# A change to a kernel

A Trainium2 kernel in Tile. Each change is traced through the code before it is run; then its result is given, and at the end why.

## The inputs

From the reference program:

~~~python
D_MODEL = 1024
BATCH = 1
SEQ = 256
DEPTH = 2
HEAD_DIM = 64
RWKV_HEADS = 8
RWKV_DIM = RWKV_HEADS * HEAD_DIM
DECAY_LORA = 64
ICLR_LORA = 64
GATE_LORA = 128
GA_Q_HEADS = 8
GA_KV_HEADS = 2
WA_Q_HEADS = 8
WA_KV_HEADS = 2
WINDOW = 128
BLOCK = 128
GRID_W = 64
ROPE_THETA = 10000.0
D_FF = 2816
N_BRANCH = 3
NORM_EPS = 1e-6
LNX_EPS = HEAD_DIM * 1e-5
NEG_INF = -1e30
RWKV_SPLITS = (RWKV_DIM, RWKV_DIM, RWKV_DIM, DECAY_LORA, DECAY_LORA, ICLR_LORA, ICLR_LORA, GATE_LORA)
RWKV_COLS = 3 * RWKV_DIM + 2 * DECAY_LORA + 2 * ICLR_LORA + GATE_LORA
GA_COLS = (GA_Q_HEADS + 2 * GA_KV_HEADS) * HEAD_DIM
WA_COLS = (WA_Q_HEADS + 2 * WA_KV_HEADS) * HEAD_DIM
GATE_COLS = N_BRANCH * D_MODEL
IN_COLS = RWKV_COLS + GA_COLS + WA_COLS + GATE_COLS
kernel_name = 'hybrid_rwkv7_axial_gqa_swa_macaron'
~~~

The reference program's inputs, by name, type and shape:

~~~text
x: float32 [1, 256, 1024]
ffn1_norm: float32 [2, 1024]
ffn1_w_up: float32 [2, 1024, 5632]
ffn1_w_down: float32 [2, 2816, 1024]
mix_norm: float32 [2, 1024]
w_in: float32 [2, 1024, 6528]
rwkv_mu: float32 [2, 1920]
rwkv_w0: float32 [2, 2, 512]
rwkv_w2: float32 [2, 2, 64, 512]
rwkv_a0: float32 [2, 2, 512]
rwkv_a2: float32 [2, 2, 64, 512]
rwkv_g2: float32 [2, 128, 512]
rwkv_k_k: float32 [2, 512]
rwkv_k_a: float32 [2, 512]
rwkv_r_k: float32 [2, 8, 64]
rwkv_lnx_g: float32 [2, 512]
rwkv_lnx_b: float32 [2, 512]
ga_q_norm: float32 [2, 64]
ga_k_norm: float32 [2, 64]
wa_sink: float32 [2, 8]
w_o_rwkv: float32 [2, 512, 1024]
w_o_ga: float32 [2, 512, 1024]
w_o_wa: float32 [2, 512, 1024]
w_out: float32 [2, 1024, 1024]
ffn2_norm: float32 [2, 1024]
ffn2_w_up: float32 [2, 1024, 5632]
ffn2_w_down: float32 [2, 2816, 1024]
final_norm: float32 [1024]
~~~

## The kernel

This version passes the check below. Parts that the changes do not touch are left out, as marked.

~~~python
from contextlib import ExitStack
import numpy as np
import concourse.bass as bass
import concourse.tile as tile
from concourse import mybir
F32 = mybir.dt.float32
F32R = mybir.dt.float32r
AF = mybir.ActivationFunctionType
ALU = mybir.AluOpType
AX = mybir.AxisListType
PSUM = bass.MemoryType.PSUM
D = 1024
S = 256
DFF = 2816
EPS = 1e-6
NRAW, NHI, NLO = 4, 4, 4
class Net:
    def __init__(self, ctx, tc, a, out):
        self.tc, self.nc, self.a, self.out = tc, tc.nc, a, out
        nc = tc.nc
        self.base = ctx.enter_context(tc.tile_pool(name="base", bufs=1))
        self.wp = ctx.enter_context(tc.tile_pool(name="wp", bufs=1))
        self.ps = ctx.enter_context(tc.tile_pool(name="ps", bufs=4, space=PSUM))
        b = self.base
        self.x = b.tile([128, 2, D], F32, name="x_res")
        self.hT = [b.tile([128, 8, S], F32R, name=f"hT{i}") for i in range(2)]
        self.ident = b.tile([128, 128], F32, name="ident")
        self.mhalf = b.tile([128, 16], F32, name="mhalf")
        nc.gpsimd.memset(self.mhalf, -0.5)
        self.first = True
    def load_x(self):
        nc, a = self.nc, self.a
        for t in range(2):
            for j in range(2):
                nc.sync.dma_start(out=self.x[:, t, 512 * j:512 * j + 512],
                                  in_=a["x"][0, 128 * t:128 * t + 128, 512 * j:512 * j + 512])
        nc.sync.dma_start(out=self.ident, in_=a["c_ident"])
    def unit(self, *srcs, lo_engine=None):
        nc = self.nc
        raw = self.wp.tile([128, 1024], F32, name="w_raw", tag="w_raw", bufs=NRAW)
# ... lines 41 to 51 left out
        hi = self.wp.tile([128, 1024], F32R, name="w_hi", tag="w_hi", bufs=NHI)
        lo = self.wp.tile([128, 1024], F32R, name="w_lo", tag="w_lo", bufs=NLO)
# ... lines 54 to 56 left out
    def mm3(self, out, xT, k, ts, wu, ws, start, stop):
        mm = self.nc.tensor.matmul
        xh, xl = xT[0][:, k, ts], xT[1][:, k, ts]
        wh, wl = wu[0][:, ws], wu[1][:, ws]
        mm(out, xh, wh, start=start, stop=False)
        mm(out, xh, wl, start=False, stop=False)
        mm(out, xl, wh, start=False, stop=stop)
    def acc(self, shape, name):
        return self.ps.tile(shape, F32, name=name, tag="acc", bufs=4)
    def bank(self, shape, name):
        return self.ps.tile(shape, F32, name=name, tag="aux", bufs=4)
    def split_T(self, src, n, dst, k0, ts, scale=1.0):
        nc = self.nc
        for j in range(0, n, 4):
            m = min(4, n - j)
            p = self.bank([128, 512], "tp")
            for i in range(m):
                nc.tensor.transpose(p[:, 128 * i:128 * i + 128], src[:, 128 * (j + i):128 * (j + i) + 128], self.ident)
            pv = p[:, :128 * m].rearrange("p (k t) -> p k t", k=m)
            self.split(pv, dst[0][:, k0 + j:k0 + j + m, ts], dst[1][:, k0 + j:k0 + j + m, ts], scale)
    def split(self, pv, hi, lo, scale=1.0):
        nc = self.nc
        nc.scalar.activation(hi, pv, AF.Copy, scale=scale)
        if scale == 1.0:
            nc.vector.tensor_tensor(lo, pv, hi.bitcast(F32), ALU.subtract)
        else:
            nc.vector.scalar_tensor_tensor(lo, pv, scale, hi.bitcast(F32), ALU.mult, ALU.subtract)
    def gain(self, src, alloc):
        t = alloc()
        self.nc.sync.dma_start(out=t[:, 0:D], in_=src.unsqueeze(0).to_broadcast([128, D]))
        return t
    def normed(self, t, g):
        nc = self.nc
        h = g[:, D * (t + 1):D * (t + 2)]
        ss = self.wp.tile([128, 1], F32, name="ss", tag="ss", bufs=2)
        rs = self.wp.tile([128, 1], F32, name="rs", tag="rs", bufs=2)
        nc.scalar.activation(h, self.x[:, t, :], AF.Square, accum_out=ss)
        nc.gpsimd.tensor_scalar(ss, ss, 1.0 / D, EPS, ALU.mult, ALU.add)
        nc.gpsimd.tensor_tensor(rs, ss, self.mhalf[:, 0:1], ALU.pow)
        nc.vector.scalar_tensor_tensor(h, self.x[:, t, :], rs, g[:, 0:D], ALU.mult, ALU.mult)
        return h
    def norm_T(self, t, g):
        self.split_T(self.normed(t, g), 8, self.hT, 0, slice(128 * t, 128 * t + 128))
    def store(self, t, g):
        self.nc.sync.dma_start(out=self.out[0, 128 * t:128 * t + 128, :], in_=self.normed(t, g))
    def follow(self, nxt, alloc):
        g = self.gain(nxt, alloc)
        last = len(nxt.shape) == 1 and nxt is self.a["final_norm"]
        return (lambda t: self.store(t, g)) if last else (lambda t: self.norm_T(t, g))
    def down(self, yT, w, nk, scale, then, tail=4):
        nc = self.nc
        acc = [[self.acc([128, 512], f"dn{t}{h}") for h in range(2)] for t in range(2)]
        held = []
# ... lines 110 to 124 left out
    def ffn(self, l, which, nxt, head=None):
        nc, a, tc = self.nc, self.a, self.tc
        wu, wd = a[f"{which}_w_up"][l], a[f"{which}_w_down"][l]
        with tc.tile_pool(name="ffn", bufs=1) as fp:
            sgv = [[fp.tile([128, 512], F32, name=f"{n}{i}") for i in range(3)] for n in ("sg", "av")]
            aT = [fp.tile([128, 22, S], F32R, name=f"aT{i}") for i in range(2)]
            alloc = lambda: fp.tile([128, 3 * D], F32, name="gh")
# ... lines 132 to 135 left out
            for g in range(6):
                ng = 512 if g < 5 else 256
                def one(kind, first):
                    res = [self.acc([128, 512], f"up{kind}{t}") for t in range(2)]
                    units = []
# ... lines 141 to 165 left out
                for t in range(2):
                    sg, av = sgv[0][(2 * g + t) % 3], sgv[1][(2 * g + t) % 3]
                    nc.scalar.activation(sg[:, :ng], gate[t][:, gs], AF.Silu)
                    nc.vector.tensor_tensor(av[:, :ng], sg[:, :ng], up[t][:, us], ALU.mult)
                    self.split_T(av, ng // 128, aT, 4 * g, slice(128 * t, 128 * t + 128))
            self.down(aT, wd, 22, 0.5, self.follow(nxt, alloc))
KAP = float(np.exp(-0.5))
R_MU, R_W0, R_A0, R_KK, R_KA, R_RK, R_LG, R_LB, R_N = 0, 15, 23, 31, 35, 39, 43, 47, 51
PARTS = [("rwkv_mu", 15), ("rwkv_w0", 8), ("rwkv_a0", 8), ("rwkv_k_k", 4), ("rwkv_k_a", 4), ("rwkv_r_k", 4), ("rwkv_lnx_g", 4), ("rwkv_lnx_b", 4)]
QKV0, GATE0 = 1920, 3456
def load_consts(n):
    nc, a, b = n.nc, n.a, n.base
    n.mask = b.tile([128, 128], F32, name="mask")
    n.eye2 = b.tile([128, 64], F32, name="eye2")
    n.bones = b.tile([128, 128], F32, name="bones")
    n.hsel = b.tile([128, 2], F32, name="hsel")
    n.scanm = b.tile([128, 520], F32, name="scanm")
    for t, nm in ((n.mask, "c_mask"), (n.eye2, "c_eye2"), (n.bones, "c_bones"), (n.hsel, "c_hsel"), (n.scanm, "c_scan")):
        nc.scalar.dma_start(out=t, in_=a[nm])
class Mixer:
    def __init__(self, n, l, mp):
        self.n, self.l, self.mp, self.nc, self.a = n, l, mp, n.nc, n.a
    def t(self, shape, name, tag=None, bufs=1, dt=F32):
        return self.mp.tile(shape, dt, name=name, tag=tag or name, bufs=bufs)
    def params(self):
        nc, l, a, n = self.nc, self.l, self.a, self.n
        rows = self.t([R_N, 128], "prow", tag="LR")
        r = 0
        for nm, k in PARTS:
            src = a[nm][l]
            if len(src.shape) == 2:
                src = src.rearrange("h c -> (h c)")
            nc.scalar.dma_start(out=rows[r:r + k, :], in_=src.rearrange("(n p) -> n p", p=128))
            r += k
        pp = n.bank([128, 512], "parp")
        nc.tensor.transpose(pp[:, :R_N], rows, n.ident[:R_N, :R_N])
        par = self.t([128, R_N], "par")
        nc.vector.tensor_copy(par, pp[:, :R_N])
        self.par = par
        self.c1 = self.t([128, 15], "c1")
        self.c2 = self.t([128, 15], "c2")
        self.wa0h = self.t([128, 16], "wa0h")
        self.kah = self.t([128, 4], "kah")
        self.ka1 = self.t([128, 4], "ka1m")
        v = nc.gpsimd.tensor_scalar
        v(self.c1, par[:, 0:15], -1.0, 1.0, ALU.mult, ALU.add)
        v(self.c2, par[:, 0:15], 0.5, None, ALU.mult)
        v(self.wa0h, par[:, 15:31], 0.5, None, ALU.mult)
        v(self.kah, par[:, R_KA:R_KA + 4], 0.5, None, ALU.mult)
        v(self.ka1, par[:, R_KA:R_KA + 4], -0.5, 1.0, ALU.mult, ALU.add)
        self.w2 = self.t([128, 512], "w2")
        self.a2 = self.t([128, 512], "a2")
        self.g2 = self.t([128, 512], "g2")
        nc.scalar.dma_start(out=self.w2, in_=a["rwkv_w2"][l].rearrange("d j c -> (d j) c"))
        nc.scalar.dma_start(out=self.a2, in_=a["rwkv_a2"][l].rearrange("d j c -> (d j) c"))
        nc.scalar.dma_start(out=self.g2, in_=a["rwkv_g2"][l])
    def proj(self, c0, first=False, lo=None):
        n, w = self.n, self.a["w_in"][self.l]
        res = [n.acc([128, 512], f"pj{t}") for t in range(2)]
        units = []
        for kp in range(4):
            u = n.unit(w[256 * kp:256 * kp + 256, c0:c0 + 512].rearrange("(k p) c -> p k c", p=128), lo_engine=lo)
            units.append(u)
            if not first:
                for kk in range(2):
                    for t in range(2):
                        k = 2 * kp + kk
                        n.mm3(res[t], n.hT, k, slice(128 * t, 128 * t + 128), u, slice(512 * kk, 512 * kk + 512), k == 0, k == 7)
        if first:
            for t in range(2):
                for k in range(8):
                    n.mm3(res[t], n.hT, k, slice(128 * t, 128 * t + 128), units[k // 2], slice(512 * (k % 2), 512 * (k % 2) + 512), k == 0, k == 7)
        return res
    def qkv(self):
        nc = self.nc
        att = self.t([128, 16 * 256], "att", tag="Z")
        self.qk = att[:, 0:3072].rearrange("p (t c) -> p t c", t=2)
        self.kT = att[:, 3072:3584].rearrange("p (k s) -> p k s", k=2)
        self.rope = att[:, 3584:4096].rearrange("p (i t c) -> p i t c", i=4, t=2)
        nc.scalar.dma_start(out=self.rope, in_=self.a["c_rope"].rearrange("i p t c -> p i t c"))
        at2 = self.t([128, 16 * 256], "at2", tag="LR")
        self.t2 = at2[:, 0:640]
        self.qT = at2[:, 640:1664].rearrange("p (k s) -> p k s", k=4)
        self.P = [at2[:, 1664 + 512 * i:2176 + 512 * i].rearrange("p (t s) -> p t s", t=2) for i in range(2)]
        self.PT = [at2[:, 2688 + 512 * i:3200 + 512 * i].rearrange("p (t s) -> p t s", t=2) for i in range(2)]
        self.wam = at2[:, 3712:3968]
        self.sm = at2[:, 3968:4096]
        at3 = self.t([128, 8 * 256], "at3", tag="LA")
        self.cg = at3[:, 0:512].rearrange("p (i t c) -> p i t c", i=4, t=2)
        self.gq = at3[:, 512:640].rearrange("p (i c) -> p i c", i=2)
        self.sink = at3[:, 640:648]
        self.t1 = at3[:, 704:1344]
        nc.scalar.dma_start(out=self.wam, in_=self.a["c_wam"])
        nc.scalar.dma_start(out=self.gq[:, 0, :], in_=self.a["ga_q_norm"][self.l].unsqueeze(0).to_broadcast([128, 64]))
        nc.scalar.dma_start(out=self.gq[:, 1, :], in_=self.a["ga_k_norm"][self.l].unsqueeze(0).to_broadcast([128, 64]))
        nc.scalar.dma_start(out=self.sink, in_=self.a["wa_sink"][self.l].unsqueeze(0).to_broadcast([128, 8]))
        for i in range(2):
            g = self.gq[:, i, :]
            nc.gpsimd.tensor_tensor(self.cg[:, 2 * i], self.rope[:, 0], g.unsqueeze(1).to_broadcast([128, 2, 64]), ALU.mult)
            gs = g.rearrange("p (r h f) -> p r h f", r=2, h=2)
            for t in range(2):
                so = self.cg[:, 2 * i + 1, t].rearrange("p (r h f) -> p r h f", r=2, h=2)
                si = self.rope[:, 1, t].rearrange("p (r h f) -> p r h f", r=2, h=2)
                for h in range(2):
                    nc.gpsimd.tensor_tensor(so[:, :, h], si[:, :, h], gs[:, :, 1 - h], ALU.mult)
        for i in range(3):
            r = self.proj(QKV0 + 512 * i, first=(i == 0))
            for t in range(2):
                nc.scalar.activation(self.qk[:, t, 512 * i:512 * i + 512], r[t], AF.Copy)
    def attention(self, kind):
        nc, n = self.nc, self.n
        V = nc.vector
        o = 768 * kind
        qk = self.qk
        if kind == 0:
            ss = self.sm[:, 0:20].rearrange("p (t h) -> p t h", t=2)
            rs = self.sm[:, 20:40].rearrange("p (t h) -> p t h", t=2)
            for t in range(2):
                nc.scalar.activation(self.t1, qk[:, t, 0:640], AF.Square)
                V.tensor_reduce(ss[:, t], self.t1.rearrange("p (h c) -> p h c", c=64), AX.X, ALU.add)
            nc.gpsimd.tensor_scalar(self.sm[:, 0:20], self.sm[:, 0:20], 1.0 / 64, EPS, ALU.mult, ALU.add)
            nc.gpsimd.tensor_tensor(self.sm[:, 20:40], self.sm[:, 0:20], n.mhalf[:, 0:1].to_broadcast([128, 20]), ALU.pow)
        for t in range(2):
            x = qk[:, t, o:o + 640]
            xh = x.rearrange("p (h c) -> p h c", c=64)
            t2h = self.t2.rearrange("p (h c) -> p h c", c=64)
            if kind == 0:
                secs = [(0, 8, self.cg[:, 0, t], self.cg[:, 1, t]), (8, 10, self.cg[:, 2, t], self.cg[:, 3, t])]
                nr, f = 2, 16
            else:
                secs = [(0, 10, self.rope[:, 2, t], self.rope[:, 3, t])]
                nr, f = 1, 32
            for h0, h1, C, Sn in secs:
                m = h1 - h0
                for r in range(nr):
                    for h in range(2):
                        dst = slice(32 * r + f * h, 32 * r + f * h + f)
                        src = slice(32 * r + f * (1 - h), 32 * r + f * (1 - h) + f)
                        V.tensor_tensor(t2h[:, h0:h1, dst], xh[:, h0:h1, src], Sn[:, dst].unsqueeze(1).to_broadcast([128, m, f]), ALU.mult)
                nc.gpsimd.tensor_tensor(xh[:, h0:h1, :], xh[:, h0:h1, :], C.unsqueeze(1).to_broadcast([128, m, 64]), ALU.mult)
            V.tensor_tensor(x, x, self.t2, ALU.add)
            if kind == 0:
                V.tensor_tensor(xh, xh, rs[:, t].unsqueeze(2).to_broadcast([128, 10, 64]), ALU.mult)
        for t in range(2):
            ts = slice(128 * t, 128 * t + 128)
            p = n.bank([128, 512], "qTp")
            for j in range(4):
# ... lines 313 to 315 left out
            nc.tensor.transpose(p[:, :128], qk[:, t, o + 512:o + 640], n.ident)
            nc.scalar.activation(self.kT[0:64, 0, ts], p[0:64, :128], AF.Copy)
            nc.scalar.activation(self.kT[64:128, 0, ts], p[0:64, :128], AF.Copy)
            V.tensor_copy(self.kT[0:64, 1, ts], p[64:128, :128])
            V.tensor_copy(self.kT[64:128, 1, ts], p[64:128, :128])
        yT = [self.t([128, 4, S], f"yT{i}", tag=f"yT{i}", bufs=2, dt=F32R) for i in range(2)]
        sm = self.sm
        yps = {}
        def soft(h):
            pr, e, kv = h // 2, h % 2, h // 4
            ep = slice(64 * e, 64 * e + 64)
            sc = n.bank([128, 2, 256], "sc")
            for t in range(2):
                nc.tensor.matmul(sc[:, t, :], self.qT[ep, pr, 128 * t:128 * t + 128], self.kT[ep, kv, :], start=True, stop=True)
            if kind == 1:
                mid = sc.rearrange("p t s -> p (t s)")[:, 128:384]
                V.tensor_tensor(mid, mid, self.wam, ALU.add)
            c = 40 + 8 * (h % 4)
            mx, nm, den = sm[:, c:c + 2], sm[:, c + 2:c + 4], sm[:, c + 4:c + 6]
            V.tensor_reduce(mx, sc, AX.X, ALU.max)
            if kind == 1:
                V.scalar_tensor_tensor(nm, mx, 0.125, self.sink[:, h:h + 1].to_broadcast([128, 2]), ALU.mult, ALU.max)
                V.tensor_scalar(nm, nm, -1.0, None, ALU.mult)
            else:
                V.tensor_scalar(nm, mx, -0.125, None, ALU.mult)
            P = self.P[h % 2]
            for t in range(2):
                nc.scalar.activation(P[:, t, :], sc[:, t, :], AF.Exp, scale=0.125, bias=nm[:, t:t + 1], accum_out=den[:, t:t + 1])
            if kind == 1:
                es = sm[:, c + 6:c + 8]
                nc.scalar.activation(es, nm, AF.Exp, bias=self.sink[:, h:h + 1])
                V.tensor_tensor(den, den, es, ALU.add)
            V.reciprocal(den, den)
            for t in range(2):
                V.tensor_scalar(P[:, t, :], P[:, t, :], den[:, t:t + 1], None, ALU.mult)
        def pv(h):
            pr, e, kv = h // 2, h % 2, h // 4
            ep = slice(64 * e, 64 * e + 64)
            P = self.P[h % 2]
            pt = n.bank([128, 2, 256], "ptp")
            for t in range(2):
                for kt in range(2):
                    nc.tensor.transpose(pt[:, kt, 128 * t:128 * t + 128], P[:, t, 128 * kt:128 * kt + 128], n.ident)
            PT = self.PT[h % 2]
            nc.scalar.activation(PT, pt, AF.Copy)
            if e == 0:
                yps[pr] = n.bank([128, 512], "yp")
            yp = yps[pr]
            for kt in range(2):
                nc.tensor.matmul(yp[ep, :256], qk[:, kt, o + 640 + 64 * kv:o + 704 + 64 * kv], PT[:, kt, :], start=(kt == 0), stop=(kt == 1))
            if e == 1:
                n.split(yp[:, :256], yT[0][:, pr, :], yT[1][:, pr, :])
        soft(0)
        for h in range(8):
            if h < 7:
                soft(h + 1)
            pv(h)
        return yT
    def rwkv_proj(self):
        nc, n, w = self.nc, self.n, self.a["w_in"][self.l]
        self.RKV = self.t([128, 3, 4, S], "RKV")
        self.LG = self.t([128, 3, S], "LG")
        scr = self.t([128, 520], "projpad", tag="kd")
        pad = [scr[:, 260 * i:260 * i + 258] for i in range(2)]
        scr2 = self.t([128, 512], "projsum", tag="kas", bufs=2)
        shts = [scr2[:, 256 * i:256 * i + 256] for i in range(2)]
        for p in pad:
            nc.gpsimd.memset(p[:, 0:1], 0.0)
            nc.gpsimd.memset(p[:, 257:258], 0.0)
        i = 0
        for g in (3, 1, 0, 2):
            if g == 0:
                self.lora_act()
                self.kk_norm()
            nch = 3 if g == 3 else 4
            wd = 128 * nch
            acc = [n.acc([128, 512], f"rk{j}") for j in range(nch)]
            units = []
            for kp in range(4):
                u = n.unit(w[256 * kp:256 * kp + 256, 512 * g:512 * g + wd].rearrange("(k p) c -> p k c", p=128))
                units.append(u)
            for kp in range(4):
                for j in range(nch):
                    for kk in range(2):
                        k = 2 * kp + kk
                        wh, wl = (x[:, wd * kk + 128 * j:wd * kk + 128 * j + 128] for x in units[kp])
                        mm = nc.tensor.matmul
                        o = acc[j][:, :S]
                        mm(o, wh, n.hT[0][:, k, :], start=(k == 0), stop=False)
                        mm(o, wh, n.hT[1][:, k, :], start=False, stop=False)
                        mm(o, wl, n.hT[0][:, k, :], start=False, stop=(k == 7))
            for j in range(nch):
                ch = 4 * g + j
                dst = self.LG[:, j, :] if g == 3 else self.RKV[:, g, j, :]
                p = pad[i % 2]
                i += 1
                nc.scalar.activation(p[:, 1:257], acc[j][:, :S], AF.Copy)
                nc.scalar.activation(dst, acc[j][:, :S], AF.Copy, scale=self.c1[:, ch:ch + 1])
                tt = shts[i % 2]
                nc.gpsimd.tensor_tensor(tt, p[:, 0:256], p[:, 2:258], ALU.add)
                nc.vector.scalar_tensor_tensor(dst, tt, self.c2[:, ch:ch + 1], dst, ALU.mult, ALU.add)
    def lora_act(self):
        nc = self.nc
        nc.scalar.activation(self.LG[:, 0, :], self.LG[:, 0, :], AF.Tanh)
        nc.scalar.activation(self.LG[:, 2, :], self.LG[:, 2, :], AF.Tanh, scale=0.5)
        nc.vector.tensor_scalar(self.LG[:, 2, :], self.LG[:, 2, :], 0.5, 0.5, ALU.mult, ALU.add)
    def head_rsqrt(self, sq, npair, mul, add, floor, nm):
        nc, n = self.nc, self.n
        sp = n.bank([128, 512], "hs")
        W = 2 * npair
        for t in range(2):
            for p in range(npair):
                nc.tensor.matmul(sp[:, W * t + 2 * p:W * t + 2 * p + 2], sq[:, p, 128 * t:128 * t + 128], n.hsel, start=True, stop=True)
        ss = self.t([128, 16], "hss", bufs=2)
        nc.vector.tensor_scalar(ss[:, :2 * W], sp[:, :2 * W], mul, add, ALU.mult, ALU.max if floor else ALU.add)
        nc.gpsimd.tensor_tensor(ss[:, :2 * W], ss[:, :2 * W], n.mhalf[:, :2 * W], ALU.pow)
        rb = nm.rearrange("p (h c) -> p h c", c=64)
        nc.scalar.activation(rb, ss[:, :2 * W].unsqueeze(2).to_broadcast([128, 2 * W, 64]), AF.Copy)
        banks = []
        for p0 in range(0, npair, 2):
# ... lines 436 to 439 left out
            banks.append(b)
        return banks
    def kk_norm(self):
        nc = self.nc
        self.kkh = self.t([128, 4, S], "kkh")
        scr = self.t([128, 2048], "kkscr", tag="bk8")
        sq = scr[:, 0:1024].rearrange("p (a s) -> p a s", a=4)
        for p in range(4):
            nc.scalar.activation(self.kkh[:, p, :], self.RKV[:, 1, p, :], AF.Copy, scale=self.par[:, R_KK + p:R_KK + p + 1])
        nc.scalar.activation(sq, self.kkh, AF.Square)
        banks = self.head_rsqrt(sq, 4, 1.0, 1e-24, True, scr[:, 1024:2048])
        for i in range(2):
            v = self.kkh[:, 2 * i:2 * i + 2, :]
            nc.vector.scalar_tensor_tensor(v, banks[i], 0.5, v, ALU.mult, ALU.mult)
    def prep(self, hf):
        nc, n = self.nc, self.n
        V = nc.vector
        ps = slice(2 * hf, 2 * hf + 2)
        r, k, v = (self.RKV[:, i, ps, :] for i in range(3))
        kk = self.kkh[:, ps, :]
        self.BK = self.t([128, 16, 2, 64], "BK", tag="bk8")
        self.ARV = self.t([128, 16, 3, 64], "ARV")
        self.kas = self.t([128, 2, S], "kas", bufs=2)
        self.Wc = self.t([128, 2, 2, 4], "Wc", bufs=2)
        for d in range(2):
            def R(x):
                return (x if d == 0 else x[:, :, ::-1]).rearrange("p a (c t) -> p a c t", c=4)
            ds = slice(64 * d, 64 * d + 64)
            wp, ap = n.bank([128, 2, S], "lw"), n.bank([128, 2, S], "la")
            sw = self.t([128, 2, 4, 65], "sw")
            th = self.t([128, 2, S], "tha")
            nc.gpsimd.memset(sw[:, :, :, 0:1], 0.0)
            for pp in range(2):
                p = 2 * hf + pp
                cs = slice(128 * p, 128 * p + 128)
                nc.tensor.matmul(wp[:, pp, :], self.w2[ds, cs], self.LG[ds, 0, :], start=True, stop=True)
                nc.tensor.matmul(ap[:, pp, :], self.a2[ds, cs], self.LG[ds, 1, :], start=True, stop=True)
                rv = (lambda x: x) if d == 0 else (lambda x: x[:, ::-1])
                nc.scalar.activation(sw[:, pp, :, 1:65], rv(wp[:, pp, :]).rearrange("p (c t) -> p c t", c=4), AF.Tanh, scale=0.5, bias=self.wa0h[:, 4 * d + p:4 * d + p + 1])
                nc.scalar.activation(th[:, pp, :], rv(ap[:, pp, :]), AF.Tanh, scale=0.5, bias=self.wa0h[:, 8 + 4 * d + p:8 + 4 * d + p + 1])
            V.tensor_scalar(sw[:, :, :, 1:65], sw[:, :, :, 1:65], 1.0, None, ALU.add)
            flat = sw.rearrange("p a c t -> p (a c t)")
            cs = flat
            V.tensor_tensor_scan(cs, n.scanm, flat, 0.0, ALU.mult, ALU.add)
            E1 = self.t([128, 2, 4, 65], "E1")
            Wi = self.t([128, 2, 4, 64], "Wi")
            nc.scalar.activation(E1.rearrange("p a c t -> p (a c t)"), cs, AF.Exp, scale=-0.5 * KAP)
            nc.scalar.activation(Wi, cs.rearrange("p (a c t) -> p a c t", a=2, c=4)[:, :, :, 1:65], AF.Exp, scale=0.5 * KAP)
            nc.gpsimd.tensor_copy(self.Wc[:, d], E1[:, :, :, 64])
            gs = slice(8 * d, 8 * d + 8)
            g4 = lambda x: x.rearrange("p (a c) t -> p a c t", a=2)
            V.tensor_tensor(g4(self.ARV[:, gs, 0, :]), R(r), E1[:, :, :, 1:65], ALU.mult)
            for e in range(2):
                eh = slice(64 * e, 64 * e + 64)
                V.scalar_tensor_tensor(g4(self.ARV[eh, gs, 1 + e, :]), R(kk)[eh], -2.0, E1[eh, :, :, 0:64], ALU.mult, ALU.mult)
                nc.scalar.activation(g4(self.ARV[eh, gs, 2 - e, :]), R(v)[eh], AF.Copy)
            kd = self.t([128, 2, S], "kd")
            for pp in range(2):
                p = 2 * hf + pp
                V.tensor_scalar(kd[:, pp, :], th[:, pp, :], self.kah[:, p:p + 1], self.ka1[:, p:p + 1], ALU.mult, ALU.add)
            if d == 0:
                nc.gpsimd.tensor_copy(self.kas, kd)
            else:
                nc.gpsimd.tensor_tensor(self.kas, self.kas, kd[:, :, ::-1], ALU.add)
            kd4 = kd.rearrange("p a (c t) -> p a c t", c=4)
            th4 = th.rearrange("p a (c t) -> p a c t", c=4)
            V.tensor_tensor(kd4, R(k), kd4, ALU.mult)
            V.scalar_tensor_tensor(th4, th4, 1.0, Wi, ALU.add, ALU.mult)
            for e in range(2):
                eh = slice(64 * e, 64 * e + 64)
                V.tensor_tensor(g4(self.BK[eh, gs, e, :]), R(kk)[eh], th4[eh], ALU.mult)
                nc.gpsimd.tensor_tensor(g4(self.BK[eh, gs, 1 - e, :]), kd4[eh], Wi[eh], ALU.mult)
    def wkv(self, hf):
        nc, n = self.nc, self.n
        V, mm = nc.vector, nc.tensor.matmul
        BK, ARV = self.BK, self.ARV
        LA = self.t([128, 2, 16, 64], "LAt", tag="LA")
        LR = self.t([128, 2, 16, 128], "LRt", tag="LR")
        Z = self.t([128, 2, 16, 128], "Zt", tag="Z")
        E = [slice(0, 64), slice(64, 128)]
        for q in range(4):
            for e in range(2):
                b = n.bank([128, 4, 128], "Lp")
                for c in range(4):
                    g = 4 * q + c
                    mm(b[:, c, :], BK[E[e], g].rearrange("p a t -> p (a t)"), ARV[E[e], g, 0:2 + e:1 + e, :], start=True, stop=True)
                gs = slice(4 * q, 4 * q + 4)
                V.tensor_tensor(LA[:, e, gs, :], b[:, :, 64:128], n.mask[:, 64:128].unsqueeze(1).to_broadcast([128, 4, 64]), ALU.mult)
                V.tensor_tensor(LR[:, e, gs, 0:64], b[:, :, 0:64], n.mask[:, 0:64].unsqueeze(1).to_broadcast([128, 4, 64]), ALU.mult)
        for e in range(2):
            for i in range(2):
                gs = slice(8 * i, 8 * i + 8)
                b1, b2 = n.bank([128, 8, 64], "T1"), n.bank([128, 8, 64], "T2")
                for g in range(8):
                    idn = n.ident[E[e], E[e]]
                    nc.tensor.transpose(b1[:, g, :], BK[E[e], 8 * i + g].rearrange("p a t -> p (a t)"), idn)
                    nc.tensor.transpose(b2[:, g, :], ARV[E[e], 8 * i + g, 1:3, :].rearrange("p a t -> p (a t)"), idn)
                nc.scalar.activation(LR[:, e, gs, 64:128], b1, AF.Copy)
                nc.scalar.activation(Z[:, e, gs, 0:64], b2, AF.Copy)
        sst = self.t([128, 2, 32, 32], "sol", tag="bk8")
        sol = sst[:, 0]
        for e in range(2):
            for b in range(2):
                p0 = 64 * e + 32 * b
                src = LA[p0:p0 + 32, e, :, 32 * b:32 * b + 32].rearrange("p g t -> p t g").unsqueeze(2).to_broadcast([32, 32, 2, 16])
                V.transpose(sol[p0:p0 + 32], src)
        stmp = self.t([128, 240], "soltmp", tag="E1")
        for s in range(1, 31):
            m = 31 - s
            tmp = stmp
            tv = tmp[:, :m * s].rearrange("p (t c) -> p t c", t=m)
            V.tensor_tensor(tv, sol[:, s + 1:32, s:s + 1].to_broadcast([128, m, s]), sol[:, s:s + 1, 0:s].to_broadcast([128, m, s]), ALU.mult)
            V.tensor_tensor(sol[:, s + 1:32, 0:s], sol[:, s + 1:32, 0:s], tv, ALU.add)
        nc.gpsimd.memset(sol.rearrange("p t s -> p (t s)")[:, 0:1024:33], 1.0)
        TD = sst[:, 1]
        V.transpose(TD.rearrange("p g t -> p t g"), sol)
        Tn = self.t([128, 16, 32], "Tn", tag="kd")
        V.transpose(Tn, TD[:, 0:16, :])
        TT = self.TT
        for e in range(2):
            for b in range(2):
                p0 = 64 * e + 32 * b
                nc.scalar.activation(TT[p0:p0 + 32, :, 32 * b:32 * b + 32], TD[p0:p0 + 32, 0:16, :], AF.Copy)
        Gt = self.t([128, 16, 32], "Gt", tag="Wi")
        gp = n.bank([128, 16, 32], "gp")
        for g in range(16):
            for e in range(2):
                mm(gp[64 * e + 32:64 * e + 64, g, :], LA[64 * e:64 * e + 32, e, g, 32:64], Tn[64 * e:64 * e + 32, g, :], start=True, stop=True)
        for e in range(2):
            nc.scalar.activation(Gt[64 * e + 32:64 * e + 64], gp[64 * e + 32:64 * e + 64], AF.Copy)
        tp = n.bank([128, 16, 32], "tp2")
        for g in range(16):
            for e in range(2):
                mm(tp[64 * e:64 * e + 32, g, :], Gt[64 * e + 32:64 * e + 64, g, :], TD[64 * e + 32:64 * e + 64, g, :], start=True, stop=True)
        for e in range(2):
            V.tensor_copy(TT[64 * e:64 * e + 32, :, 32:64], tp[64 * e:64 * e + 32])
        for i in range(2):
            b = n.bank([128, 8, 64], "lv")
            for g in range(8):
                for e in range(2):
                    mm(b[E[e], g, :], LA[E[1 - e], e, 8 * i + g, :], Z[E[1 - e], e, 8 * i + g, 0:64], start=True, stop=True)
            for e in range(2):
                (V.tensor_copy if e else nc.scalar.copy)(Z[E[e], e, 8 * i:8 * i + 8, 64:128], b[E[e]])
        for q in range(4):
            b = n.bank([128, 4, 128], "tx")
            for c in range(4):
                for e in range(2):
                    mm(b[E[e], c, :], TT[E[e], 4 * q + c, :], Z[E[e], e, 4 * q + c, :], start=True, stop=True)
            for e in range(2):
                dst = Z[E[e], e, 4 * q:4 * q + 4, :].rearrange("p c (h t) -> p c h t", h=2)[:, :, ::-1, :]
                (V.tensor_copy if e else nc.scalar.copy)(dst, b[E[e]].rearrange("p c (h t) -> p c h t", h=2))
        for q in range(4):
            b = n.bank([128, 4, 128], "rm")
            for c in range(4):
                for e in range(2):
                    mm(b[E[e], c, :], Z[E[e], e, 4 * q + c, 64:128], LR[E[e], e, 4 * q + c, :], start=True, stop=True)
            gs = slice(4 * q, 4 * q + 4)
            V.tensor_tensor(ARV[:, gs, 0, :], ARV[:, gs, 0, :], b[:, :, 0:64], ALU.add)
            V.tensor_tensor(ARV[:, gs, 1, :], b[:, :, 64:128], n.eye2.unsqueeze(1).to_broadcast([128, 4, 64]), ALU.add)
        Ss = [None]
        for c in range(3):
            b = n.bank([128, 4, 64], "st")
            for e in range(2):
                for q in range(4):
                    g = 4 * q + c
                    mm(b[E[e], q, :], LR[:, e, g, 64:128], Z[:, e, g, 0:64], start=True, stop=(c == 0))
                    if c:
                        mm(b[E[e], q, :], ARV[E[e], g, 1, :], Ss[c][E[e], q, :], start=False, stop=True)
            s = LA[:, 0, 4 * c:4 * c + 4, :]
            V.tensor_tensor(s, b[:, :, :], self.Wc.rearrange("p d a c -> p (d a) c")[:, :, c:c + 1].to_broadcast([128, 4, 64]), ALU.mult)
            Ss.append(s)
        yb = []
        for d in range(2):
            b = n.bank([128, 2, 4, 64], "y")
            for e in range(2):
                for c in range(4):
                    for pp in range(2):
                        q = 2 * d + pp
                        g = 4 * q + c
                        o = b[E[e], pp, c, :]
                        mm(o, Z[:, e, g, 0:64], LR[:, e, g, 0:64], start=True, stop=(c == 0))
                        if c:
                            mm(o, Ss[c][E[e], q, :], ARV[E[e], g, 0, :], start=False, stop=True)
            yb.append(b.rearrange("p a c t -> p a (c t)"))
        self.pz = self.t([128, 4, 512], "pz", tag="Z")
        y = self.pz[:, 0].rearrange("p (a s) -> p a s", a=2)
        nc.scalar.activation(y, yb[1][:, :, ::-1], AF.Copy)
        V.tensor_tensor(y, y, yb[0], ALU.add)
        return y
    def post(self, hf, y, yT):
        nc, n = self.nc, self.n
        V, mm = nc.vector, nc.tensor.matmul
        ps = slice(2 * hf, 2 * hf + 2)
        r, k, v = (self.RKV[:, i, ps, :] for i in range(3))
        b = n.bank([128, 2, S], "mean")
        for pp in range(2):
            mm(b[:, pp, :], n.bones, y[:, pp, :], start=True, stop=True)
        V.tensor_tensor(y, y, b, ALU.subtract)
        sq, bon = (self.pz[:, i].rearrange("p (a s) -> p a s", a=2) for i in (1, 2))
        nc.scalar.activation(sq, y, AF.Square)
        rb = self.head_rsqrt(sq, 2, 1.0 / 64, 64 * 1e-5, False, self.pz[:, 3])[0]
        V.tensor_tensor(y, y, rb, ALU.mult)
        for pp in range(2):
            p = 2 * hf + pp
            V.tensor_scalar(y[:, pp, :], y[:, pp, :], self.par[:, R_LG + p:R_LG + p + 1], self.par[:, R_LB + p:R_LB + p + 1], ALU.mult, ALU.add)
            V.scalar_tensor_tensor(bon[:, pp, :], r[:, pp, :], self.par[:, R_RK + p:R_RK + p + 1], k[:, pp, :], ALU.mult, ALU.mult)
        nc.gpsimd.tensor_tensor(bon, bon, self.kas, ALU.mult)
        bb = n.bank([128, 2, S], "bonp")
        gb = n.bank([128, 2, S], "gatep")
        for pp in range(2):
            p = 2 * hf + pp
            mm(bb[:, pp, :], n.bones, bon[:, pp, :], start=True, stop=True)
            mm(gb[:, pp, :], self.g2[:, 128 * p:128 * p + 128], self.LG[:, 2, :], start=True, stop=True)
        V.scalar_tensor_tensor(bon, bb, 64.0, v, ALU.mult, ALU.mult)
        V.tensor_tensor(y, y, bon, ALU.add)
        V.tensor_tensor(y, y, gb, ALU.mult)
        n.split(y, yT[0][:, ps, :], yT[1][:, ps, :])
    def branch(self, j, yT, wo, last=False):
        nc, n = self.nc, self.n
        w = self.a[wo][self.l]
        for h in range(2):
            gt = self.proj(GATE0 + 1024 * j + 512 * h, lo=nc.gpsimd)
            th = []
            for t in range(2):
                x = self.t([128, 512], "gth", bufs=2)
                nc.scalar.activation(x, gt[t], AF.Tanh, scale=0.5)
                th.append(x)
            cs = slice(512 * h, 512 * h + 512)
            units = [n.unit(w[256 * kp:256 * kp + 256, cs].rearrange("(k p) c -> p k c", p=128), lo_engine=nc.gpsimd) for kp in range(2)]
            for t in range(2):
                r = n.acc([128, 512], "wo")
                for k in range(4):
                    n.mm3(r, yT, k, slice(128 * t, 128 * t + 128), units[k // 2], slice(512 * (k % 2), 512 * (k % 2) + 512), k == 0, k == 3)
                m = self.merged[:, t, cs]
                if j == 1:
                    nc.vector.scalar_tensor_tensor(m, th[t], 1.0, r, ALU.add, ALU.mult)
                else:
                    nc.vector.scalar_tensor_tensor(th[t], th[t], 1.0, r, ALU.add, ALU.mult)
                    nc.gpsimd.tensor_tensor(m, m, th[t], ALU.add)
    def run(self, nxt):
        n, nc = self.n, self.nc
        self.params()
        self.qkv()
        yb = self.attention(0)
        yc = self.attention(1)
        self.rwkv_proj()
        self.TT = self.t([128, 16, 64], "TT")
        nc.gpsimd.memset(self.TT, 0.0)
        self.merged = self.t([128, 2, D], "merged")
        ya = None
        for hf in range(2):
            self.prep(hf)
            y = self.wkv(hf)
            if ya is None:
                ya = [self.t([128, 4, S], f"yT{i}", tag=f"yT{i}", bufs=2, dt=F32R) for i in range(2)]
            self.post(hf, y, ya)
        self.branch(1, yb, "w_o_ga")
        self.branch(2, yc, "w_o_wa")
        self.branch(0, ya, "w_o_rwkv")
        for t in range(2):
            n.split_T(self.merged[:, t, :], 8, n.hT, 0, slice(128 * t, 128 * t + 128), 0.5)
        n.down(n.hT, self.a["w_out"][self.l], 8, 1.0, n.follow(nxt, lambda: self.t([128, 3 * D], "gh", tag="Z")))
def consts():
# ... lines 703 to 714 left out
    c["c_scan"] = np.tile(sc.reshape(1, 520), (128, 1))
    tok = np.arange(S)
    def tab(pos, dim):
        inv = (f(10000.0) ** (-np.arange(0, dim, 2, dtype=f) / f(dim))).astype(f)
        ang = pos.astype(f)[:, None] * inv[None, :]
        cs, sn = np.cos(ang).astype(f), np.sin(ang).astype(f)
        return np.concatenate([cs, cs], 1), np.concatenate([-sn, sn], 1)
    cr, sr = tab(tok // 64, 32)
    cc, sc2 = tab(tok % 64, 32)
# ... lines 724 to 727 left out
    c["c_wam"] = np.concatenate([np.where(j <= i, 0.0, -8e30), np.where(j >= i, 0.0, -8e30)], axis=1).astype(f)
    return c
def network(tc, a, out):
    with ExitStack() as ctx:
        n = Net(ctx, tc, a, out)
        n.load_x()
        load_consts(n)
        for l in range(2):
            n.ffn(l, "ffn1", a["mix_norm"][l], head=a["ffn1_norm"][0] if l == 0 else None)
            with tc.tile_pool(name="mix", bufs=1) as mp:
                Mixer(n, l, mp).run(a["ffn2_norm"][l])
            n.ffn(l, "ffn2", a["ffn1_norm"][1] if l == 0 else a["final_norm"])
_INS = ["x", "ffn1_norm", "ffn1_w_up", "ffn1_w_down", "mix_norm", "w_in", "rwkv_mu", "rwkv_w0", "rwkv_w2",
        "rwkv_a0", "rwkv_a2", "rwkv_g2", "rwkv_k_k", "rwkv_k_a", "rwkv_r_k", "rwkv_lnx_g", "rwkv_lnx_b",
        "ga_q_norm", "ga_k_norm", "wa_sink", "w_o_rwkv", "w_o_ga", "w_o_wa", "w_out",
        "ffn2_norm", "ffn2_w_up", "ffn2_w_down", "final_norm"]
def kernel(**inputs):
# ... lines 745 to 749 left out
    a = {k: nc.dram_tensor(f"in_{k}", feed[f"in_{k}"].shape, mybir.dt.from_np(feed[f"in_{k}"].dtype), kind="ExternalInput").ap() for k in _INS}
    for k, v in cst.items():
        a[k] = nc.dram_tensor(k, v.shape, mybir.dt.from_np(v.dtype), kind="ExternalInput").ap()
    feed.update(cst)
    out = nc.dram_tensor("out_0", (1, S, D), F32, kind="ExternalOutput").ap()
    with tile.TileContext(nc) as tc:
        network(tc, a, out)
    r = run_bass_kernel_spmd(nc, [feed], core_ids=[0])
    return r.results[0]["out_0"]
~~~

## The check

Each version is built for the chip and then run in the instruction-level simulator with its race detector on. The run must end, and the outputs must be finite and agree with the reference within bounds. A version can fail by a data race, a semaphore race, a deadlock, NaN or inf, wrong values, a read of memory that it has not written, or a refusal by the build. The simulator fills memory that was never written with NaN and refuses most reads of bytes that still belong to an earlier tile. Tile gives a tile its slot at its first write; tiles of one tag take their slots in the order in which the code first writes them, while other ready work may be reordered; a deadlock over slots is found when the kernel is built. The race detector takes semaphore waits and drains, with what follows from them, as order. Queue order serves between TensorE's matmuls and transposes, except in the row-tile case below; on another engine it does not order a compute instruction's write after an earlier compute instruction's read, whatever the distance. It also counts as data races, when nothing orders them, two engines on one PSUM bank and 32-partition quadrant, reads included; two matmuls from different row tiles of one tiling mode into one bank and quadrant; and two Pool instructions in which different Q7 cores both read or both write the same 16 partitions, the cores being counted from each operand's start partition. A wait on an engine's compute instruction covers its earlier compute instructions. Most reads of SBUF or PSUM bytes last written under another tensor's name are refused, padding included.

## Change 1, to the kernel above

~~~diff
--- before.py
+++ after.py
@@ -319,6 +319,7 @@
             V.tensor_copy(self.kT[0:64, 1, ts], p[64:128, :128])
             V.tensor_copy(self.kT[64:128, 1, ts], p[64:128, :128])
         yT = [self.t([128, 4, S], f"yT{i}", tag=f"yT{i}", bufs=2, dt=F32R) for i in range(2)]
+        self.yT[kind] = yT
         sm = self.sm
         yps = {}
         def soft(h):
@@ -365,28 +366,28 @@
                 nc.tensor.matmul(yp[ep, :256], qk[:, kt, o + 640 + 64 * kv:o + 704 + 64 * kv], PT[:, kt, :], start=(kt == 0), stop=(kt == 1))
             if e == 1:
                 n.split(yp[:, :256], yT[0][:, pr, :], yT[1][:, pr, :])
+        yield
         soft(0)
         for h in range(8):
             if h < 7:
                 soft(h + 1)
             pv(h)
-        return yT
-    def rwkv_proj(self):
+            yield
+    def rwkv_begin(self):
         nc, n, w = self.nc, self.n, self.a["w_in"][self.l]
         self.RKV = self.t([128, 3, 4, S], "RKV")
         self.LG = self.t([128, 3, S], "LG")
-        scr = self.t([128, 520], "projpad", tag="kd")
+        scr = self.t([128, 520], "projpad", tag="gth", bufs=2)
         pad = [scr[:, 260 * i:260 * i + 258] for i in range(2)]
         scr2 = self.t([128, 512], "projsum", tag="kas", bufs=2)
         shts = [scr2[:, 256 * i:256 * i + 256] for i in range(2)]
         for p in pad:
             nc.gpsimd.memset(p[:, 0:1], 0.0)
             nc.gpsimd.memset(p[:, 257:258], 0.0)
-        i = 0
-        for g in (3, 1, 0, 2):
-            if g == 0:
-                self.lora_act()
-                self.kk_norm()
+        self.pads, self.shts, self.npad = pad, shts, 0
+    def rwkv_proj(self, g):
+        nc, n, w = self.nc, self.n, self.a["w_in"][self.l]
+        if True:
             nch = 3 if g == 3 else 4
             wd = 128 * nch
             acc = [n.acc([128, 512], f"rk{j}") for j in range(nch)]
@@ -407,11 +408,11 @@
             for j in range(nch):
                 ch = 4 * g + j
                 dst = self.LG[:, j, :] if g == 3 else self.RKV[:, g, j, :]
-                p = pad[i % 2]
-                i += 1
+                i = self.npad = self.npad + 1
+                p = self.pads[i % 2]
                 nc.scalar.activation(p[:, 1:257], acc[j][:, :S], AF.Copy)
                 nc.scalar.activation(dst, acc[j][:, :S], AF.Copy, scale=self.c1[:, ch:ch + 1])
-                tt = shts[i % 2]
+                tt = self.shts[i % 2]
                 nc.gpsimd.tensor_tensor(tt, p[:, 0:256], p[:, 2:258], ALU.add)
                 nc.vector.scalar_tensor_tensor(dst, tt, self.c2[:, ch:ch + 1], dst, ALU.mult, ALU.add)
     def lora_act(self):
@@ -455,12 +456,7 @@
         nc, n = self.nc, self.n
         V = nc.vector
         ps = slice(2 * hf, 2 * hf + 2)
-        r, k, v = (self.RKV[:, i, ps, :] for i in range(3))
-        kk = self.kkh[:, ps, :]
-        self.BK = self.t([128, 16, 2, 64], "BK", tag="bk8")
-        self.ARV = self.t([128, 16, 3, 64], "ARV")
-        self.kas = self.t([128, 2, S], "kas", bufs=2)
-        self.Wc = self.t([128, 2, 2, 4], "Wc", bufs=2)
+        r, k = (self.RKV[:, i, ps, :] for i in range(2))
         for d in range(2):
             def R(x):
                 return (x if d == 0 else x[:, :, ::-1]).rearrange("p a (c t) -> p a c t", c=4)
@@ -485,6 +481,13 @@
             Wi = self.t([128, 2, 4, 64], "Wi")
             nc.scalar.activation(E1.rearrange("p a c t -> p (a c t)"), cs, AF.Exp, scale=-0.5 * KAP)
             nc.scalar.activation(Wi, cs.rearrange("p (a c t) -> p a c t", a=2, c=4)[:, :, :, 1:65], AF.Exp, scale=0.5 * KAP)
+            yield
+            if d == 0:
+                kk = self.kkh[:, ps, :]
+                self.BK = self.t([128, 16, 2, 64], "BK", tag="bk8")
+                self.ARV = self.t([128, 16, 3, 64], "ARV")
+                self.kas = self.t([128, 2, S], "kas", bufs=2)
+                self.Wc = self.t([128, 2, 2, 4], "Wc", bufs=2)
             nc.gpsimd.tensor_copy(self.Wc[:, d], E1[:, :, :, 64])
             gs = slice(8 * d, 8 * d + 8)
             g4 = lambda x: x.rearrange("p (a c) t -> p a c t", a=2)
@@ -492,7 +495,6 @@
             for e in range(2):
                 eh = slice(64 * e, 64 * e + 64)
                 V.scalar_tensor_tensor(g4(self.ARV[eh, gs, 1 + e, :]), R(kk)[eh], -2.0, E1[eh, :, :, 0:64], ALU.mult, ALU.mult)
-                nc.scalar.activation(g4(self.ARV[eh, gs, 2 - e, :]), R(v)[eh], AF.Copy)
             kd = self.t([128, 2, S], "kd")
             for pp in range(2):
                 p = 2 * hf + pp
@@ -509,6 +511,16 @@
                 eh = slice(64 * e, 64 * e + 64)
                 V.tensor_tensor(g4(self.BK[eh, gs, e, :]), R(kk)[eh], th4[eh], ALU.mult)
                 nc.gpsimd.tensor_tensor(g4(self.BK[eh, gs, 1 - e, :]), kd4[eh], Wi[eh], ALU.mult)
+            yield
+    def prep_v(self, hf):
+        nc = self.nc
+        v = self.RKV[:, 2, 2 * hf:2 * hf + 2, :]
+        for d in range(2):
+            x = (v if d == 0 else v[:, :, ::-1]).rearrange("p a (c t) -> p a c t", c=4)
+            gs = slice(8 * d, 8 * d + 8)
+            for e in range(2):
+                eh = slice(64 * e, 64 * e + 64)
+                nc.scalar.activation(self.ARV[eh, gs, 2 - e, :].rearrange("p (a c) t -> p a c t", a=2), x[eh], AF.Copy)
     def wkv(self, hf):
         nc, n = self.nc, self.n
         V, mm = nc.vector, nc.tensor.matmul
@@ -536,6 +548,7 @@
                     nc.tensor.transpose(b2[:, g, :], ARV[E[e], 8 * i + g, 1:3, :].rearrange("p a t -> p (a t)"), idn)
                 nc.scalar.activation(LR[:, e, gs, 64:128], b1, AF.Copy)
                 nc.scalar.activation(Z[:, e, gs, 0:64], b2, AF.Copy)
+        yield
         sst = self.t([128, 2, 32, 32], "sol", tag="bk8")
         sol = sst[:, 0]
         for e in range(2):
@@ -550,6 +563,7 @@
             tv = tmp[:, :m * s].rearrange("p (t c) -> p t c", t=m)
             V.tensor_tensor(tv, sol[:, s + 1:32, s:s + 1].to_broadcast([128, m, s]), sol[:, s:s + 1, 0:s].to_broadcast([128, m, s]), ALU.mult)
             V.tensor_tensor(sol[:, s + 1:32, 0:s], sol[:, s + 1:32, 0:s], tv, ALU.add)
+        yield
         nc.gpsimd.memset(sol.rearrange("p t s -> p (t s)")[:, 0:1024:33], 1.0)
         TD = sst[:, 1]
         V.transpose(TD.rearrange("p g t -> p t g"), sol)
@@ -560,7 +574,7 @@
             for b in range(2):
                 p0 = 64 * e + 32 * b
                 nc.scalar.activation(TT[p0:p0 + 32, :, 32 * b:32 * b + 32], TD[p0:p0 + 32, 0:16, :], AF.Copy)
-        Gt = self.t([128, 16, 32], "Gt", tag="Wi")
+        Gt = Tn
         gp = n.bank([128, 16, 32], "gp")
         for g in range(16):
             for e in range(2):
@@ -573,6 +587,7 @@
                 mm(tp[64 * e:64 * e + 32, g, :], Gt[64 * e + 32:64 * e + 64, g, :], TD[64 * e + 32:64 * e + 64, g, :], start=True, stop=True)
         for e in range(2):
             V.tensor_copy(TT[64 * e:64 * e + 32, :, 32:64], tp[64 * e:64 * e + 32])
+        yield
         for i in range(2):
             b = n.bank([128, 8, 64], "lv")
             for g in range(8):
@@ -596,6 +611,7 @@
             gs = slice(4 * q, 4 * q + 4)
             V.tensor_tensor(ARV[:, gs, 0, :], ARV[:, gs, 0, :], b[:, :, 0:64], ALU.add)
             V.tensor_tensor(ARV[:, gs, 1, :], b[:, :, 64:128], n.eye2.unsqueeze(1).to_broadcast([128, 4, 64]), ALU.add)
+        yield
         Ss = [None]
         for c in range(3):
             b = n.bank([128, 4, 64], "st")
@@ -625,8 +641,9 @@
         y = self.pz[:, 0].rearrange("p (a s) -> p a s", a=2)
         nc.scalar.activation(y, yb[1][:, :, ::-1], AF.Copy)
         V.tensor_tensor(y, y, yb[0], ALU.add)
-        return y
-    def post(self, hf, y, yT):
+        self.y = y
+        yield
+    def post(self, hf, y, kas, yT):
         nc, n = self.nc, self.n
         V, mm = nc.vector, nc.tensor.matmul
         ps = slice(2 * hf, 2 * hf + 2)
@@ -643,7 +660,7 @@
             p = 2 * hf + pp
             V.tensor_scalar(y[:, pp, :], y[:, pp, :], self.par[:, R_LG + p:R_LG + p + 1], self.par[:, R_LB + p:R_LB + p + 1], ALU.mult, ALU.add)
             V.scalar_tensor_tensor(bon[:, pp, :], r[:, pp, :], self.par[:, R_RK + p:R_RK + p + 1], k[:, pp, :], ALU.mult, ALU.mult)
-        nc.gpsimd.tensor_tensor(bon, bon, self.kas, ALU.mult)
+        nc.gpsimd.tensor_tensor(bon, bon, kas, ALU.mult)
         bb = n.bank([128, 2, S], "bonp")
         gb = n.bank([128, 2, S], "gatep")
         for pp in range(2):
@@ -661,7 +678,7 @@
             gt = self.proj(GATE0 + 1024 * j + 512 * h, lo=nc.gpsimd)
             th = []
             for t in range(2):
-                x = self.t([128, 512], "gth", bufs=2)
+                x = self.t([128, 520], "gth", bufs=2)[:, :512]
                 nc.scalar.activation(x, gt[t], AF.Tanh, scale=0.5)
                 th.append(x)
             cs = slice(512 * h, 512 * h + 512)
@@ -678,21 +695,47 @@
                     nc.gpsimd.tensor_tensor(m, m, th[t], ALU.add)
     def run(self, nxt):
         n, nc = self.n, self.nc
+        self.yT = {}
+        def go(g, k=1):
+            for _ in range(k):
+                next(g, None)
         self.params()
         self.qkv()
-        yb = self.attention(0)
-        yc = self.attention(1)
-        self.rwkv_proj()
         self.TT = self.t([128, 16, 64], "TT")
         nc.gpsimd.memset(self.TT, 0.0)
+        self.rwkv_begin()
+        A, B, P = self.attention(0), self.attention(1), self.prep(0)
+        go(A)
+        self.rwkv_proj(3)
+        go(A, 3)
+        self.lora_act()
+        go(P)
+        self.rwkv_proj(1)
+        go(A, 3)
+        self.kk_norm()
+        self.rwkv_proj(0)
+        go(A, 2)
+        go(B, 2)
+        go(P, 2)
+        self.rwkv_proj(2)
+        go(B, 3)
+        go(P)
+        go(B, 9)
+        go(P, 9)
+        self.prep_v(0)
         self.merged = self.t([128, 2, D], "merged")
-        ya = None
-        for hf in range(2):
-            self.prep(hf)
-            y = self.wkv(hf)
-            if ya is None:
-                ya = [self.t([128, 4, S], f"yT{i}", tag=f"yT{i}", bufs=2, dt=F32R) for i in range(2)]
-            self.post(hf, y, ya)
+        ya = [self.t([128, 4, S], f"yT{i}", tag=f"yT{i}", bufs=2, dt=F32R) for i in range(2)]
+        W, P = self.wkv(0), self.prep(1)
+        go(W, 2)
+        go(P)
+        go(W, 9)
+        y0, kas0 = self.y, self.kas
+        go(P, 9)
+        self.prep_v(1)
+        self.post(0, y0, kas0, ya)
+        go(self.wkv(1), 9)
+        self.post(1, self.y, self.kas, ya)
+        yb, yc = self.yT[0], self.yT[1]
         self.branch(1, yb, "w_o_ga")
         self.branch(2, yc, "w_o_wa")
         self.branch(0, ya, "w_o_rwkv")
~~~

### Trace

1. The hunks, in order.
   - `attention` records `self.yT[kind]` and becomes a generator: one yield before `soft(0)`, one per head.
   - `rwkv_proj` splits into `rwkv_begin` and `rwkv_proj(g)`. `projpad` moves from tag "kd" to "gth" (bufs 2), and the pad index lives in `self.npad`.
   - `prep` becomes a generator. BK, ARV, kas and Wc are created after the first yield, and the v copies move to `prep_v`.
   - `wkv` gets five yields. `Gt = Tn` replaces a tile of tag "Wi". `self.y` replaces the return.
   - `post` takes `kas`. `gth` grows to [128, 520] and is sliced to 512.
   - `run` interleaves everything. TT's memset moves earlier.

2. Yield counts. `attention` has 1 + 8 = 9. A is advanced 1, 3, 3, 2 = 9, so its last head is done before B starts. B gets 2 + 3 + 9, which exhausts it. `prep` has 4: P gets 1, 2, 1, then 9. `wkv` has 5: W gets 2 then 9. `go` uses `next(g, None)`, so extra calls are harmless. A and B share `self.sm`, `self.t2`, `self.P` and `qT`, but they remain sequential.

3. Are inputs of `prep(0)` written before its reads? The first half reads `self.LG[ds, 0, :]` and `[ds, 1, :]`, and `rwkv_proj(3)` and `lora_act()` precede it. The second half reads r, k and kkh. `rwkv_proj(1)`, `kk_norm()` and `rwkv_proj(0)` precede `go(P, 2)`. The slices r and k taken early are only views. v is read in `prep_v(0)`, after `rwkv_proj(2)`. All producers come first in code, so the tracked dependencies point the right way.

4. Is ARV complete? For e=0, `prep` writes index 1 and `prep_v` index 2; for e=1 they write 2 and 1. Index 0 is r. Both d groups (0..7, 8..15) are covered, with the same reversed view as before. `prep_v(0)` precedes W's first step and `prep_v(1)` precedes `wkv(1)`. `prep_v(1)` uses the new `self.ARV`, created in the continued P. Nothing is left unwritten.

5. Tags with one slot, in order of first write:
   - "E1": p0d0, p0d1, `stmp`, p1d0, p1d1, `stmp`. `stmp` is last read in the s=30 trip, before yield 2, and prep(1)'s E1 follows `go(W, 2)`.
   - "Wi": prep(1) d=0 is written while W is suspended, and its readers come in code after the end of W. The old `Gt` would have needed that slot; `Gt = Tn` takes it away.
   - "kd": p0d1, Tn, p1d0. prep(1)'s kd comes after `go(W, 9)`.
   - "bk8": kkscr, BK, sst, BK, sst. BK of prep(1) is created after W's end.
   - "sw" and "tha": p1d0 follows the last p0d1 reader.
   - Apart from `prow` giving "LR" to `at2`, ARV and "LA"/"LR" change owner only after B and W are finished.

6. Does `Gt = Tn` overwrite live data? `gp` matmuls read `Tn[64 * e:64 * e + 32]`. The ACT copy writes `Gt[64 * e + 32:64 * e + 64]`: partitions 32..63 and 96..127, against reads of 0..31 and 64..95. The `tp` matmuls read only the newly copied rows, against `TD` of the same rows. The transpose's own output in those rows has no reader. The overwrite follows the transpose by a tracked write-after-write on one tile. Values stand.

7. "kas" has two slots: projsum takes the first, kas(0) the second, kas(1) reuses projsum's after `rwkv_proj(2)`. `kas0` is captured before `go(P, 9)` replaces `self.kas`, and `post(0)` reads slot two. Wc of prep(1) also appears only after W has read `self.Wc`. `y0` lies in pz (tag "Z"), and `post(0)` precedes `wkv(1)`, so Zt(1) waits for it without a cycle.

8. PSUM "aux" has four banks. Can a suspended `yp` starve others? After `go(A, 4)` in total, h=2 is done and `yp` of pr=1 is open. `go(P)` adds `lw` and `la`: 3 banks live. Then `soft(4)` takes `sc`, and `pv(3)` takes `ptp` while `yp` is still needed. `lw` and `la` are free after the Tanh activations, so a free slot exists. Strict rotation would hand `ptp` the bank of `yp`, but slots are drawn from the free pool at first write. The same holds for B after h=0. `kk_norm` runs after h=5, with no `yp` open.

9. Three `yT` generations share two slots: yb, yc, ya. The first write of ya is `n.split` in `post(0)`, which must wait for `branch(1, yb)`, later in code. Does the new order block that branch? It needs hT, w_raw/w_hi/w_lo, "acc", "gth" and merged. None of these tags has a first write by a blocked tile: `wkv(1)` and `post(1)` use "aux", "Z", "LA", "LR", "bk8", "kd", "E1" and "hss". projpad's last reader is in `rwkv_proj(2)`, so its "gth" slot is free. The branch can be scheduled ahead and release yb's slot; the structure is unchanged by the edit.

10. Pads. Columns 0 and 257 are memset; columns 1..256 are written per chunk. `npad` starts at 1 and alternates with shts in step. The 520-wide `gth` writes and reads only its first 512 columns, so no stale tail is read.

11. Space is close, so it is summed in bytes per partition, small tiles rounded to 32. base: 8192 + 16384 + 512 + 64 + 512 + 256 + 512 + 32 + 2080 = 28544. wp: 12·4096 + 128 = 49280. mix:
   - LR, Z, LA 40960; par and small 480; w2/a2/g2 6144; yT 16384: 63968.
   - RKV, LG 15360; kas 4096; hss 128; kkh 4096; bk8 8192; ARV 12288; Wc 128: 44288.
   - sw, tha, E1, Wi 8256; kd 2048; TT 4096; merged 8192; gth 4160: 26752.

   That makes 135008, and 212832 in all. The Trainium skill (SBUF page) leaves about 208 KiB, so next to nothing remains. kd fell by 32 and gth rose by 64: growth is 32. Parts of `head_rsqrt` and `attention` are left out; an allocation there is not judged.

12. Operands. Every moved instruction keeps its engine and memory, and GpSimd touches only SBUF (`kas`, `Wc`, pads). PSUM readers stay on ACT and DVE. `R`, `kk` and `ps` survive yields as generator locals, and no removed block carried a manual wait.

13. Weighing. No certain fault was found. The riskiest access is `ptp` drawn while a suspended `yp` is open, closed by `lw`/`la` being released by their Tanh reads. Next is the space, nearly all of it used; the `kd` shrink offsets half the `gth` growth. The forecast is that the version passes, with residual risk in a build-time refusal or slot deadlock.

Verdict before the run: it passes the check (chance of passing: 84 in 100).

### Result

The version passed the check.

## Why change 1 passed

A near version deadlocked:

~~~text
DeadlockException: Deadlock detected!
Tile ARV_3409 (needed by I-3459, InstActivation from kernel.py::523) is waiting for a slot of tag 'ARV' (without tag= or offset=, a tile's tag is its name) of pool 'mix' (bufs=1); all of that tag's slots are held by ARV_2524.
Tile pz_3405 (needed by I-3484, InstTensorScalarPtr from kernel.py::662) is waiting for a slot of tag 'Z' of pool 'mix' (bufs=1); all of that tag's slots are held by Zt_2874.
Tile Gt_3104 (needed by I-3138, InstActivation from kernel.py::583) is waiting for a slot of tag 'Wi' of pool 'mix' (bufs=1); all of that tag's slots are held by Wi_3093.
[cut]
~~~

From that version to this one:

~~~diff
--- before.py
+++ after.py
@@ -378,5 +378,5 @@
         self.RKV = self.t([128, 3, 4, S], "RKV")
         self.LG = self.t([128, 3, S], "LG")
-        scr = self.t([128, 520], "projpad", tag="kd")
+        scr = self.t([128, 520], "projpad", tag="gth", bufs=2)
         pad = [scr[:, 260 * i:260 * i + 258] for i in range(2)]
         scr2 = self.t([128, 512], "projsum", tag="kas", bufs=2)
@@ -575,5 +575,5 @@
                 p0 = 64 * e + 32 * b
                 nc.scalar.activation(TT[p0:p0 + 32, :, 32 * b:32 * b + 32], TD[p0:p0 + 32, 0:16, :], AF.Copy)
-        Gt = self.t([128, 16, 32], "Gt", tag="Wi")
+        Gt = Tn
         gp = n.bank([128, 16, 32], "gp")
         for g in range(16):
@@ -644,5 +644,5 @@
         self.y = y
         yield
-    def post(self, hf, y, yT):
+    def post(self, hf, y, kas, yT):
         nc, n = self.nc, self.n
         V, mm = nc.vector, nc.tensor.matmul
@@ -661,5 +661,5 @@
             V.tensor_scalar(y[:, pp, :], y[:, pp, :], self.par[:, R_LG + p:R_LG + p + 1], self.par[:, R_LB + p:R_LB + p + 1], ALU.mult, ALU.add)
             V.scalar_tensor_tensor(bon[:, pp, :], r[:, pp, :], self.par[:, R_RK + p:R_RK + p + 1], k[:, pp, :], ALU.mult, ALU.mult)
-        nc.gpsimd.tensor_tensor(bon, bon, self.kas, ALU.mult)
+        nc.gpsimd.tensor_tensor(bon, bon, kas, ALU.mult)
         bb = n.bank([128, 2, S], "bonp")
         gb = n.bank([128, 2, S], "gatep")
@@ -679,5 +679,5 @@
             th = []
             for t in range(2):
-                x = self.t([128, 512], "gth", bufs=2)
+                x = self.t([128, 520], "gth", bufs=2)[:, :512]
                 nc.scalar.activation(x, gt[t], AF.Tanh, scale=0.5)
                 th.append(x)
@@ -730,10 +730,10 @@
         go(P)
         go(W, 9)
+        y0, kas0 = self.y, self.kas
         go(P, 9)
         self.prep_v(1)
-        y0 = self.y
-        self.post(0, y0, ya)
+        self.post(0, y0, kas0, ya)
         go(self.wkv(1), 9)
-        self.post(1, self.y, ya)
+        self.post(1, self.y, self.kas, ya)
         yb, yc = self.yT[0], self.yT[1]
         self.branch(1, yb, "w_o_ga")
~~~

The place that could most easily have broken is tag "Wi", which has one slot. `go(W, 2)` suspends `wkv(0)`, then `go(P)` writes `Wi` of `prep(1)`. Its readers come only after `go(W, 9)`. One of them, `nc.gpsimd.tensor_tensor(g4(self.BK[eh, gs, 1 - e, :]), kd4[eh], Wi[eh], ALU.mult)`, writes the new `BK`, whose tag "bk8" is held by `sst` until the `tp2` matmuls have read `TD`. Those matmuls also read `Gt`.

The near version had `Gt = self.t([128, 16, 32], "Gt", tag="Wi")`. Its message says that `Gt_3104` waits for the slot held by `Wi_3093`. That closes the ring: `Gt` waits for `Wi`, `Wi` for the new `BK`, `BK` for `sst`, and `sst` for matmuls that need `Gt`. The message names the first link; the rest is read from the code. `pz_3405` and `ARV_3409` queue behind the unfinished `wkv(0)`.

`Gt = Tn` asks for no slot. It is sound because the `gp` matmuls read `Tn` on partitions 0..31 and 64..95, while the copy writes 32..63 and 96..127. In the kernel before the change, `prep(1)` began only after `wkv(0)` had been written out, so `Gt` preceded the next `Wi`. The deciding rule, slots given in the order of first writes, comes from the check's description.

On a chip. No chip run of this version is shown, and a pass in the simulator leaves that open.

The trace in hindsight. The forecast was right. Step 5 decided it: it saw that `Wi` of `prep(1)` is written while W is suspended and that `Gt = Tn` removes the request; step 6 closed the value risk by partitions. Step 10 says that `npad` starts at 1, but the code sets it to 0 and 1 is the first value used, which changes nothing. The sum in step 11 recounts to 212832 bytes. Step 8 rested on slots coming from the free pool and step 11 on left-out allocations; the pass settles that the build found room and no slot cycle. Step 13 ranked `ptp` first, although the near run points at "Wi".

To carry over. When generators interleave two stages that share one-slot tags, list the tags first written after each suspension, and check that no suspended stage still has to claim a slot whose new holder is released only through instructions of that stage that need the tile claiming it.
